# A change to a kernel

A Trainium2 kernel in raw Bass. Each change is traced through the code before it is run; then its result is given, and at the end why.

## The inputs

From the reference program:

~~~python
D_MODEL = 1024
BATCH = 1
SEQ = 128
DEPTH = 2
DEC_BATCH = 1
DEC_SEQ = 512
PAST_LEN = 128
GRID_W = 64
D_SSM = 1024
HEAD_DIM_SSM = 64
N_HEADS_SSM = D_SSM // HEAD_DIM_SSM
N_GROUPS_SSM = 4
D_STATE = 128
D_CONV = 5
SSD_CHUNK = 128
CONV_DIM = D_SSM + 2 * N_GROUPS_SSM * D_STATE
D_GMLP = 1024
N_GROUPS_GMLP = 8
GMLP_GROUP_DIM = D_GMLP // N_GROUPS_GMLP
GMLP_CHUNK = 128
IN_SIZES = (CONV_DIM, D_SSM, 2 * N_HEADS_SSM, D_GMLP, D_GMLP, D_GMLP, D_MODEL, D_MODEL)
D_IN = CONV_DIM + D_SSM + 2 * N_HEADS_SSM + 3 * D_GMLP + 2 * D_MODEL
EPS = 1e-6
kernel_name = 'hybrid_ssd_gmlp_diffusion_step'
_drawn_inputs = setup_inputs
def setup_inputs(seed: int = 0) -> dict:
    key = jax.random.key(seed)
    ks = jax.random.split(key, 24)
    nrm = jax.random.normal
    f32 = jnp.float32
    dt_lo = CONV_DIM + D_SSM
    dt_hi = dt_lo + 2 * N_HEADS_SSM
    w_in = nrm(ks[5], (DEPTH, D_MODEL, D_IN), f32) * D_MODEL ** -0.5
    w_in = w_in.at[:, :, dt_lo:dt_hi].multiply(0.1)
    dt_init = jnp.exp(jax.random.uniform(ks[8], (DEPTH, 2, N_HEADS_SSM), f32,
                                         np.log(1e-3), np.log(1e-1)))
    dt_bias = dt_init + jnp.log(-jnp.expm1(-dt_init))
    return {
        'x_prompt': nrm(ks[0], (BATCH, SEQ, D_MODEL), f32),
        'x_sample': nrm(ks[1], (DEC_BATCH, DEC_SEQ, D_MODEL), f32),
        'state_ssm': 0.5 * nrm(ks[2], (DEC_BATCH, DEPTH, 2, N_HEADS_SSM, HEAD_DIM_SSM, D_STATE), f32),
        'c': nrm(ks[3], (DEC_BATCH, D_MODEL), f32),
        'c_ctx': nrm(ks[4], (D_MODEL,), f32),
        'w_ada': nrm(ks[6], (DEPTH, D_MODEL, 3 * D_MODEL), f32) * 0.5 * D_MODEL ** -0.5,
        'b_ada': 0.01 * nrm(ks[7], (DEPTH, 3 * D_MODEL), f32),
        'norm_w': 1.0 + 0.1 * nrm(ks[9], (DEPTH, D_MODEL), f32),
        'w_in': w_in,
        'conv_w': nrm(ks[10], (DEPTH, D_CONV, CONV_DIM), f32) * D_CONV ** -0.5,
        'conv_b': 0.01 * nrm(ks[11], (DEPTH, CONV_DIM), f32),
        'dt_bias': dt_bias,
        'a_log': jnp.log(jax.random.uniform(ks[12], (DEPTH, 2, N_HEADS_SSM), f32, 1.0, 16.0)),
        'd_skip': 1.0 + 0.1 * nrm(ks[13], (DEPTH, N_HEADS_SSM), f32),
        'ssm_norm_w': 1.0 + 0.1 * nrm(ks[14], (DEPTH, D_SSM), f32),
        'w_out_m': nrm(ks[15], (DEPTH, D_SSM, D_MODEL), f32) * D_SSM ** -0.5,
        'sgu_ln_w': 1.0 + 0.1 * nrm(ks[16], (DEPTH, D_GMLP), f32),
        'sgu_ln_b': 0.1 * nrm(ks[17], (DEPTH, D_GMLP), f32),
        'w_sp': nrm(ks[18], (DEPTH, N_GROUPS_GMLP, GMLP_CHUNK, GMLP_CHUNK), f32) * GMLP_CHUNK ** -0.5,
        'b_sp': 1.0 + 0.1 * nrm(ks[19], (DEPTH, N_GROUPS_GMLP, GMLP_CHUNK), f32),
        'w_out_g': nrm(ks[20], (DEPTH, D_GMLP, D_MODEL), f32) * D_GMLP ** -0.5,
        'w_out': nrm(ks[21], (DEPTH, D_MODEL, D_MODEL), f32) * D_MODEL ** -0.5,
        'final_norm_w': 1.0 + 0.1 * nrm(ks[22], (D_MODEL,), f32),
    }
def setup_inputs(seed=0):
    import zlib
    import numpy as np
    out = dict(_drawn_inputs(seed))
    spreads = {}
    factors = {'conv_b': 2.886,
     'd_skip': 12.576,
     'sgu_ln_w': 5.518,
     'sgu_ln_b': 4.897,
     'b_sp': 5.325,
     'ssm_norm_w': 2.768}
    for name, (base, spread) in spreads.items():
        noise = np.random.default_rng([zlib.crc32(name.encode()), seed]).standard_normal(out[name].shape)
        drawn = base * np.exp(spread * noise) if base else spread * noise
        out[name] = __import__('jax').numpy.asarray(drawn.astype(out[name].dtype))
    for name, factor in factors.items():
        out[name] = (out[name] * factor).astype(out[name].dtype)
    return out
~~~

## The kernel

This version passes the check below. Parts that the changes do not touch are left out, as marked.

~~~python
from contextlib import ExitStack
import concourse.bass as bass
from concourse import mybir
P = 128
DEPTH, DM = 2, 1024
KC = DM // P
CTX, LAT = 128, 512
TOK = CTX + LAT
HALF = TOK // 2
GW, GH = 64, LAT // 64
NCH = TOK // P
NH, HD, NG = 16, 64, 4
# ... lines 13 to 33 left out
RAWT = NRAW = 3
DTG = 4
# ... lines 36 to 83 left out
XS_AT = {p + 1: j for j, p in enumerate(CONV_AT[8:])}
XG_AT = {p + 5: j for j, p in enumerate(CONV_AT[8:])}
# ... lines 86 to 98 left out
STANDS = sorted([(at, "a", n) for n, at in enumerate(A_AT) if n > 0]
                + [(PBB_AT, "pbb", 0)]
                + [(at, "sp", n) for n, at in enumerate(SP_AT)] + [(at, "b", n) for n, at in enumerate(B_AT)])
def stands(p):
    return [(at[1], what, n) for at, what, n in STANDS if at[0] == p]
JOBS_FIRST = [(0, q, h) for q in (1, 0) for h in (0, 1)]
NF = len(JOBS_FIRST)
# ... lines 106 to 113 left out
def order_act():
    out = [(8 * (T_UZ + n + 1), "uz", n) for n in range(16)] + [(8 * (T_G + 2 * j + 1), "glg", j) for j in range(8)]
    out += [(8 * p + k + 0.5, what, n) for (p, k), what, n in STANDS if p > T_UZ and what in ("a", "b")]
    out += [(8 * 25 + 4, "store", 7), (8 * 27 + 4, "root", 0), (8 * 27 + 1, "wsphi", 0)] + [(8 * p + k + 5, "yghi", j) for j, (p, k) in enumerate(SP_AT)]
    return [(what, n) for at, what, n in sorted(out)]
def order_dve():
    out = [(8 * (T_UZ + n + 1) + 1, "uz", n) for n in range(1, 16, 2)]
    out += [(8 * (T_G + 2 * j + 2) + 1, "og", j) for j in range(8)]
    out += [(8 * p + k - 1.5, "a", n) for n, (p, k) in enumerate(A_AT) if 7 <= n < NU]
    out += [(at, "bn", c) for c, at in enumerate(BN_AT)] + [(8 * 26 + 7.5, "var", 0), (8 * 27 + 5, "rv", 0),
# ... lines 124 to 126 left out
    for j, (p, k) in enumerate(SP_AT):
        out += [(8 * p + k + 4, "sp", j), (8 * p + k + 7, "yglo", j)]
    out += [(8 * p + k, "b", n) for n, (p, k) in enumerate(B_AT)]
# ... lines 130 to 142 left out
def build(nc, xT, wts, wada, cT, bada, normw, finalw, ssmw, convw, dtb, alog, dskip, lnw, lnb,
# ... lines 144 to 156 left out
    def place(name, shape, at, dt=F32):
        return nc.alloc_sbuf_tensor_at(name, shape, dt, offset=at)
# ... lines 159 to 163 left out
    ACTB = KC * TOK * 4
# ... lines 165 to 169 left out
    w_st = new("w_st", [P, 2, KC * P])
    w_hi = new("w_hi", [P, 2, KC * P], F32R)
    w_lo = new("w_lo", [P, 2, KC * P], F32R)
    r_v = region(ACTB)
    v_tok = place("v_tok", [P, KC, NCH, P], r_v)
    yg_hi = place("yg_hi", [P, KC, TOK], r_v, F32R)
    mg = place("mg", [P, KC, TOK], r_v)
    xf = place("xf", [P, KC, TOK], r_v)
    mh_lo = place("mh_lo", [P, KC, TOK], r_v, F32R)
    r_uz = region(KC * (TOK + 2) * 4)
    p_lo = place("p_lo", [P, KC, TOK + 2], r_uz, F32R)
# ... lines 181 to 187 left out
    xr = place("xr", [P, KC, TOK], r_x)
# ... lines 189 to 191 left out
    p_hi = place("p_hi", [P, KC, TOK + 2], r_bc, F32R)
# ... lines 193 to 197 left out
    xo = place("xo", [P, 2, PITCH], r_t + 20 * PITCH)
    scp = place("scp", [P, KC, 32], r_t + 20 * PITCH)
    dts = place("dts", [P, KC, 2, 32], r_t + 28 * PITCH)
    dmat = place("dmat", [P, 2, HPG, P], r_t)
    mmat = place("mmat", [P, 2, HPG, P], r_t + 8192)
    gdt = place("gdt", [P, 2, HPG, P], r_t + 12288)
    gm = place("gm", [P, 2, 2, P], r_t + 16384)
    yab = place("yab", [P, 2, GC], r_t + 18432)
    scan_tmp = place("scan_tmp", [P, DM], r_t + 4096)
    wsp_sb = place("wsp_sb", [P, 8, P], r_t + 8192)
    pbb = place("pbb", [P, 8, P], r_t + 12288)
    wsp_hi = place("wsp_hi", [P, 8, P], r_t, F32R)
    wsp_lo = place("wsp_lo", [P, 8, P], r_t + 4096, F32R)
    ones_r = place("ones_r", [P, P], r_t + 16384, F32R)
    ctx_st = place("ctx_st", [P, 2 * GC], r_t + 18432)
    r_wp = region(8 * DM)
# ... lines 214 to 220 stand in the diff
    xs = [place(f"xs{i}", [P, NCH, 4, 32], r_uz + (6 + i) * TOK * 4) for i in range(2)]
    xw = place("xw", [P, 2, 2, HPG, HD], r_c + 2 * TOK * 4)
    bs = [place(f"bs{g}", [P, NCH, 4, 32], r_uz + BS_ROW[g] * TOK * 4) for g in range(NG)]
    bt = [place(f"bt{g}", [P, NCH, P], r_uz + (1 + g) * TOK * 4) for g in range(NG)]
    dtx = place("dtx", [P, 4, NCH, 32], r_uz)
    cum_bc = [place(f"cum_bc{i}", [P, 2, HPG, P], at) for i, at in enumerate((r_t + 4096, r_c + 2 * TOK * 4))]
    r_a0, r_a1 = region(4096), region(4096)
    ada_row = place("ada_row", [P, 2, 512], r_a1)
    ada_acc = [place(f"ada_acc{i}", [P, 2, 512], at) for i, at in enumerate((r_a0, r_a1))]
    st_at = [r_r + i * 4096 for i in range(5)] + [r_wp, r_wp + 4096, r_a0]
    states = [place(f"states{i}", [P, DM], at) for i, at in enumerate(st_at)]
    tm = place("tm", [P, NCH, 64], r_a1)
    ex = place("ex", [P, 4, NCH, NH], r_a1 + 1280)
    ncf = place("ncf", [P, NCH, NH], r_a1 + 2560)
    ebs = place("ebs", [P, NCH, NH], r_a1 + 2880)
    r_cum = region(TOK * 4)
    cum_t = place("cum_t", [80, TOK], r_cum)
    r_ex = region(2 * GC * 4)
    ex_bc = [place(f"ex_bc{i}", [P, 2, GC], at) for i, at in enumerate((r_cum, r_ex))]
# ... lines 240 to 267 left out
    bsh = new("bsh", [P, RAWT + 1, 2])
    sel = new("sel", [P, 32])
    acc = [ctx.enter_context(nc.psum_tensor(f"acc{i}", [P, 2, 512], F32)) for i in range(2)]
    X = [ctx.enter_context(nc.psum_tensor(f"X{i}", [P, 512], F32)) for i in range(4)]
# ... lines 272 to 276 left out
    consts_in, consts_made, x_in = sem("consts_in"), sem("consts_made"), sem("x_in")
    norm_in, x_part = sem("norm_in"), [sem(f"x_part{i}") for i in range(KC // 2 - 1)]
    again_in = sem("again_in")
# ... lines 280 to 283 left out
    pre_in = [sem(f"pre_in{i}") for i in range(2 * NF)]
    row_mm, row_out, job_read = sem("row_mm"), sem("row_out"), sem("job_read")
# ... lines 286 to 313 left out
    dtw_in, dts_ready, dt_done = sem("dtw_in"), sem("dts_ready"), sem("dt_done")
# ... lines 315 to 326 left out
    TILE_SHIFT = X[1][:, HALF + 2:HALF + 2 + 2 * RAWT].rearrange("p (t v) -> p t v", t=RAWT)
# ... lines 328 to 350 left out
    def store_y(eng, n):
        part, (k0, k1) = [(part, ks) for part in range(len(LAST)) for ks in LAST_KS[part]][n]
        rows = slice(P * LAST[part][0], P * LAST[part][1])
        eng.dma_start(yT[:, k0:k1, rows], xr[:, k0:k1, rows]).then_inc(out_done, 16)
    block = ctx.enter_context(nc.Block())
    @block.sync
    def _(sp):
        def weight(t, slot):
            L, p = divmod(t, NT)
            at = L * (N_TILES) + weight_at(p)
            dst, src = w_st[:, slot, :], wts[at, :, :]
# ... lines 362 to 366 left out
        def half_weight(t, half):
            cols = slice(4 * P * half, 4 * P * (half + 1))
            sp.dma_start(w_st[:, t, cols], wts[weight_at(t), :, cols]).then_inc((w_half, w_landed)[half][t], 16)
# ... lines 370 to 377 left out
        def b_gather(L, g):
            sp.wait_ge(tile_done, L * NT + RAWT)
# ... lines 380 to 407 left out
        def first_x(i):
            k = slice(2 * i, 2 * i + 2)
            sp.dma_start(xr[:, k, :], xT[:, k, :]).then_inc(x_part[i] if i < len(x_part) else x_in, 16)
        sp.dma_start(c_sb[:, :, :], cT).then_inc(c_in, 16)
        first_ada(0)
        sp.dma_start(bada_sb[:, :, :], bada).then_inc(norm_in, 16)
        sp.dma_start(normw_sb[:, :, :], normw).then_inc(norm_in, 16)
        sp.dma_start(ea[:, :], alog).then_inc(norm_in, 16)
        half_weight(0, 0)
        first_x(0)
        first_x(1)
        half_weight(1, 0)
        first_ada(1)
        first_x(2)
        dt_weight(0)
        half_weight(0, 1)
        half_weight(1, 1)
        first_x(3)
        first_ada(2)
        sp.wait_ge(w_split, FIRST_SPLIT[0][-1])
# ... lines 428 to 441 stand in the diff
            if p in XG_AT:
                x_gather(L, XG_AT[p])
            if p == XG_LAST + 1:
                for half in xf_stored:
                    sp.wait_ge(half, 32 * KC // 2 * (L + 1))
                sp.dma_start(wsp_sb[:, :, :], wsp[L, :, :, :]).then_inc(wsp_in, 16)
                sp.dma_start(pbb[:, :, :].rearrange("p g n -> p (g n)"), bsp[L:L + 1, :].partition_broadcast(P))\
                    .then_inc(wsp_in, 16)
            j = (p - T_G - 5) // 2
            if 0 <= j < KC and p == T_G + 2 * j + 5:
                evacuated(sp, L * NT + T_G + 2 * j + 1)
                sp.dma_start(mga_dram[:, j, :], c_buf[(1, 4)[j % 2]][:, :]).then_inc(mga_out[j % 2], 16)
            if p == T_ZM + 1:
                sp.wait_ge(tile_done, L * NT + T_ZM)
                for half in xf_stored:
                    sp.wait_ge(half, 32 * KC // 2 * (L + 1))
                for i, k in enumerate((slice(0, KC // 2), slice(KC // 2, KC))):
# ... lines 459 to 479 left out
    def _(pool):
# ... lines 481 to 491 left out
        nc.gpsimd.affine_select(out=ident[:, :], in_=ident[:, :], compare_op=ALU.not_equal, fill=1.0,
                                base=0, pattern=[[-1, P]], channel_multiplier=1).then_inc(consts_made, 1)
# ... lines 494 to 499 left out
        def split_hi(slot, q):
            nc.gpsimd.tensor_copy(quarter(w_hi, slot, q), quarter(w_st, slot, q)).then_inc(s_pool, 1)
        def split_lo(slot, q, n):
            pool.wait_ge(s_pool, n)
            nc.gpsimd.tensor_tensor(quarter(w_lo, slot, q), quarter(w_st, slot, q), f(quarter(w_hi, slot, q)),
                                    ALU.subtract).then_inc(w_split, 1)
        base, made = own.n, 0
        for half in range(2):
            for slot in range(2):
                pool.wait_ge((w_half, w_landed)[half][slot], 16)
                for n in range(2):
                    cols = slice(2 * P * (2 * half + n), 2 * P * (2 * half + n + 1))
                    nc.gpsimd.tensor_copy(w_hi[:, slot, cols], w_st[:, slot, cols]).then_inc(s_pool, 1)
                for n in range(2):
# ... lines 514 to 516 left out
                    nc.gpsimd.tensor_tensor(w_lo[:, slot, cols], w_st[:, slot, cols], f(w_hi[:, slot, cols]),
# ... lines 518 to 527 left out
    def _(pe):
        mm = nc.tensor.matmul
# ... lines 530 to 533 left out
        def v_tile(t, part, ready=None, hooks=()):
# ... lines 535 to 539 left out
            if part == 0:
                if j > 0:
                    pe.wait_ge(v_made, 2 * L + j)
                if ready is not None:
                    pe.wait_ge(hpre_ready, 8 * (ready[2] + 1))
            step = 0
            for i in range(VKS):
                k = VKS * part + i
                pe.wait_ge(w_split, WQ * t + 3 + i)
                if ready is not None:
                    for r in ready[0:2]:
                        pe.wait_ge(r, 8 * ready[2] + k + 1)
                for c, out in outs:
# ... lines 553 to 558 left out
                    for n, (w, x) in enumerate(((w_hi, h_hi), (w_lo, h_hi), (w_hi, h_lo))):
                        last = mm(out.rearrange("p (t n) -> p t n", t=VT), x[:, k, P * c:P * (c + 1)],
                                  w[:, s, :].rearrange("p (t k n) -> p k t n", t=VT, n=P)[:, i, :, :],
                                  start=(k == 0 and n == 0), stop=(k == KC - 1 and n == 2))
                    step += 1
                    if step == VKS * NCH:
                        last.then_inc(tile_done, 1)
                    for at, hook in hooks:
                        if step == -(-at * VKS * NCH // KC):
                            hook()
        def tile(t, hi, lo, ready=None, hooks=(), more=0, ks=KS):
            acc_ready(t)
            for n, k in enumerate(ks):
                last = chunk(t, k, hi, lo, ready, more)
                if n == KC - 1:
                    last.then_inc(tile_done, 1)
                for at, hook in hooks:
                    if at == n + 1:
# ... lines 577 to 586 stand in the diff
                    n1 = HALF + hf * more
                    last = mm(a[:, hf, 0:n1], w[:, s, cols], x[:, k, hf * HALF:hf * HALF + n1],
                              start=(k == 0 and n == 0), stop=(k == KC - 1 and n == 2))
            return last
        def dt_part(L, half):
            sums = dt_sums(L)
            if half == 0 and L > 0:
                acc_ready(("dt", L))
            pe.wait_ge(dts_ready, 2 * L + half + 1)
            for hf, at, n, v in ((0, 0, CTX, 0), (0, CTX, HALF - CTX, 1), (1, 0, HALF, 1)):
                for j in range(DTG):
                    k = DTG * half + j
                    mm(sums[hf][32 * j:32 * j + 32, at:at + n], dts[:, k, v, :], xr[:, k, hf * HALF + at:hf * HALF + at + n],
                       start=(half == 0 and at == 0), stop=(half == 1 and hf == 0 and at > 0))
        def dt_shift(L):
            sums = dt_sums(L)
            for k in range(KC):
                j = k % DTG
                last = mm(sums[2][32 * j:32 * j + 32, :], dtw[:, k, :], mods[:, 3 * L, :, k],
# ... lines 606 to 615 stand in the diff
            def chunks(*tk):
                for t, k in tk:
                    last = chunk(t, k, p_hi, p_lo, ready)
                return last
            def shifts(half):
# ... lines 621 to 646 stand in the diff
                dt_shift(0)
            tile(2, p_hi, p_lo, ready=ready,
                 hooks=[(2, lambda: first_mm(3)), (4, lambda: first_tp(3)), (6, first_shifts), (8, last_shifts)])
        def job_mm(n):
            pe.wait_ge(sums_made, n)
            pe.wait_ge(job_read, NF + n - 1)
            sums = job_part[:, :, :].rearrange("p v (j b) -> p b v j", b=4)
            for b in range(4):
                last = mm(X[2][32 * b:32 * b + 32, 0:8].rearrange("p (v j) -> p v j", v=2), sel[:, :], sums[:, b, :, :],
                          start=True, stop=True)
            last.then_inc(ada_mm, 1)
        def keep_pace(n, bank=acc[0][:, 1, :]):
            for _ in range(n):
                mm(bank[:, 0:2 * P], ident[:, :], tri[:, :, :].rearrange("p d n -> p (d n)"), start=True, stop=True)
        def first_mm(n, ks=range(KC)):
            pe.wait_ge(sc_ready, 1)
            at = 4 * n
            if n >= 1:
                pe.wait_ge(job_read, n)
            for k in ks:
                j = k % DTG
                if j == 0:
                    pe.wait_ge(pre_in[(at + k // 2) // 2], 32)
                last = mm(job_rows(n)[32 * j:32 * j + 32, :], scp[:, k, :], ada_first(at + k // 2)[:, k % 2, :],
                          start=(k < DTG), stop=(k >= DTG))
            if k == KC - 1:
                last.then_inc(row_mm, 1)
        def first_tp(n):
            pe.wait_ge(row_out, n + 1)
            if n > 0:
                pe.wait_ge(job_read, n)
            for j in range(4):
                for b in range(4):
                    last = mm(X[2][32 * b:32 * b + 32, 0:8].rearrange("p (v j) -> p j v", v=2)[:, j, :],
# ... lines 681 to 684 left out
        def stat_mm(n):
            pe.wait_ge(ssq_ready, n + 1)
            for c in range(NCH):
                for b in range(4):
                    last = mm(X[0][32 * b:32 * b + 32, c:c + 1], tokens(ssq, c, b), ones[:, 0:1], start=True, stop=True)
            last.then_inc(stat_ready, 1)
        def last_tiles(t, hi, lo):
            for part, (c0, c1) in enumerate(LAST):
                rows = slice(P * c0, P * c1)
                for j in range(2):
# ... lines 695 to 697 left out
                    for at, k in enumerate(KS):
# ... lines 699 to 701 left out
                        for n, (w, x) in enumerate(((w_hi, hi), (w_lo, hi), (w_hi, lo))):
                            last = mm(a[:, part, 0:P * (c1 - c0)], w[:, s, cols], x[:, k, rows],
# ... lines 704 to 713 left out
        def first_sums(part):
            pe.wait_ge(ssq_ready, 2 * DEPTH + 1 + part)
            for c in range(*LAST[part]):
                for b in range(4):
                    last = mm(X[3 * part][32 * b:32 * b + 32, c:c + 1], tokens(ssq, c, b), ones[:, 0:1],
# ... lines 719 to 721 left out
        def last_sums(part):
            pe.wait_ge(sq_ready, 8 * 2 * DEPTH + KC + 2 * part)
            for c in range(*LAST[part]):
                for b in range(4):
                    last = mm(X[3 * part][32 * b:32 * b + 32, c:c + 1], tokens(c_buf[3], c, b), ones[:, 0:1],
# ... lines 727 to 740 left out
        def dt_transposes(L):
            pe.wait_ge(dtrow_ready, L + 1)
            for c in range(NCH):
                for b in range(4):
                    last = mm(X[2][32 * b:32 * b + 32, 32 * c:32 * (c + 1)], tokens(c_buf[0], c, b), sel[:, :],
                              start=True, stop=True)
            if L == 0:
                pe.wait_ge(hrows_ready, 1)
                for b in range(4):
                    last = mm(X[2][32 * b:32 * b + 32, 32 * NCH:32 * (NCH + 4)], ones[:, 0:32],
                              hrows[:, :, :].rearrange("p l h -> p (l h)"), start=True, stop=True)
            last.then_inc(tmT_ready, 1)
        def dt_cums2(L):
            pe.wait_ge(tm_ready, L + 1)
            pe.wait_ge(v_made, 2 * L + 1)
            for cols, w, terms in ((slice(0, 80), tri[:, 0, :], tm[:, :, 32:48]),
                                   (slice(80, 160), tri[:, 1, :], tm[:, :, 48:64]),
                                   (slice(160, 320), ones[:, :], tm[:, :, 32:64])):
                for b in range(4):
                    mm(X[3][32 * b:32 * b + 32, cols], tokens(w, 0, b), terms, start=True, stop=True)
            for c in range(NCH):
                rows = xcols((X[2], X[3][:, 320:320 + P]), c)
                for at, d, mask in ((0, 0, tri[:, 0, :]), (32, 1, tri[:, 1, :]), (64, 1, maskb[:, :])):
                    last = mm(rows[at:at + NH, :], tm[:, c, 32 + NH * d:32 + NH * (d + 1)], mask,
                              start=True, stop=True)
            last.then_inc(cum_mm, 1)
        def a_burst(L, a):
# ... lines 768 to 775 left out
            mm(X[3][:, cols], bt[g][:, c, :], xw[:, s, :, :, :].rearrange("p d h w -> p (d h w)")[:, cols],
               start=True, stop=True).then_inc(s_mm, 1)
        def b_burst(L, b):
# ... lines 779 to 781 left out
            if b >= 2:
# ... lines 783 to 788 left out
                if c > 0:
                    cg = bc[:, 4 + g, off:off + P]
                    for d in range(2):
                        for i in range(2):
                            cols = slice(g * GC + P * i, g * GC + P * (i + 1))
                            last = mm(X[u % 2][:, d * GC + P * i:d * GC + P * (i + 1)],
                                      states[2 * (c - 1) + d][:, cols], cg, start=True, stop=True)
            if b < NU:
# ... lines 797 to 802 left out
                last = mm(X[2][:, 0:P], bc[:, g, off:off + P], bc[:, 4 + g, off:off + P], start=True, stop=True)
            if b >= 3 and b % 2 == 1:
                pe.wait_ge(m_ready, base + b - 1)
                for s, u in enumerate((b - 3, b - 2)):
                    c, g = B_UNITS[u]
                    for h in range(HPG):
                        i, e = divmod(h, 2)
                        last = mm(X[3][HD * e:HD * (e + 1), GC * s + P * i:GC * s + P * (i + 1)],
# ... lines 811 to 813 left out
        def pbb_products(L):
# ... lines 815 to 818 left out
            for i in range(2):
                for w in (wsp_hi, wsp_lo):
                    last = mm(X[i][:, :], ones_r[:, :], w[:, 4 * i:4 * i + 4, :].rearrange("p g n -> p (g n)"),
                              start=w is wsp_hi, stop=w is wsp_lo)
            last.then_inc(pbb_mm, 1)
        def spatial(L, g):
# ... lines 825 to 829 left out
            for c in range(NCH):
                last = mm(xcols((X[0], X[1]), c), v_tok[:, g, c, :], wsp_sb[:, g, :],
                          start=True, stop=True)
            last.then_inc(sp_mm, 1)
        pe.wait_ge(consts_made, 1)
        pe.wait_ge(sel_ready, 1)
        keep_pace(4)
        first_mm(0, range(DTG))
        keep_pace(1)
        first_mm(0, range(DTG, KC))
        keep_pace(2)
        first_tp(0)
        keep_pace(4)
        for L in range(DEPTH):
# ... lines 844 to 853 left out
            else:
                pe.wait_ge(sh_ready, 2 * L)
                tile(T0, p_hi, p_lo, ready=(phi_ready, plo_ready, L), more=2,
                     hooks=[(4, lambda: stat_mm(2 * L)), (6, lambda: stat_bc(2 * L))])
                for half in range(2):
                    dt_part(L, half)
                dt_shift(L)
            for p in range(1 if L > 0 else RAWT, T_G):
                hooks = within(p)
                if p == (RAWT if L == 0 else 1):
                    hooks = [(6, lambda: dt_transposes(L))]
                raw_rows = p < RAWT
                rows, more = ((p_hi, p_lo), 2) if raw_rows else (h, 0)
                ready = (hhi_ready, h_ready, L) if RAWT <= p < RAWT + 3 else None
                if p in V_AT:
                    v_tile(T0 + p, V_AT.index(p) % VT, hooks=hooks, ready=ready)
                else:
                    tile(T0 + p, *rows, ready=ready, hooks=hooks, more=more)
                if p == CUMS_AT:
                    dt_cums2(L)
            for j in range(8):
                p = T_G + 2 * j
                tile(T0 + p, *h, hooks=within(p))
                tile(T0 + p + 1, yg_hi, yg_lo, ready=(yghi_ready, yg_ready, L) if j == 0 else None,
# ... lines 878 to 880 left out
            for p in range(T_M, T_OUT):
                if p in GLM_AT:
                    tile(T0 + p, *h, hooks=[(5, lambda: stat_mm(2 * L + 1))] if p == GLM_AT[1] else [])
                else:
                    tile(T0 + p, ym_hi, ym_lo, ready=(ymhi_ready, ym_ready, L) if p == OM_AT[0] else None,
# ... lines 886 to 888 left out
            for j in range(8):
# ... lines 890 to 893 left out
                tile(T0 + T_OUT + j, mh_hi, mh_lo, ready=(mhi_ready, mh_ready, L) if j == 0 else None,
# ... lines 895 to 899 left out
    def _(act):
# ... lines 901 to 913 left out
        def root(n):
            act.wait_ge(stat_ready, n + 1)
            A(rst[:, 0, :], X[0][:, 0:NCH], ACT.Sqrt, scale=1.0 / DM, bias=eps_sb[:, 0:1]).then_inc(root_ready, 1)
        def rs_copy(n):
            act.wait_ge(rbc_ready, n + 1)
            lat, ctx_rows = bc_banks(n)
            A(c_buf[4][:, CTX:TOK], lat[:, :], ACT.Copy)
            A(c_buf[4][:, 0:CTX], ctx_rows[:, 0:P], ACT.Copy).then_inc(rs_ready, 1)
        def warm_root():
            own.link(A(warm[:, :], eps_sb[:, :], ACT.Sqrt))
        def square(n, k, src):
            if k >= 2:
                act.wait_ge(sq_used, sq_base(n) + k - 1)
            elif n > 0:
                act.wait_ge(stat_ready, n)
            A(c_buf[2 + k % 2][:, :], src, ACT.Square).then_inc(sq_ready, 1)
        def final_weight(k, rows):
# ... lines 931 to 936 stand in the diff
                act.wait_ge(ada_mm, n - 1)
            A(ada_row[:, n % 2, :], job_rows(n), ACT.Copy).then_inc(row_out, 1)
        def first_p(k):
            act.wait_ge(amul_ready, k // (KC // 2) + 1)
            for v, cols in ((0, slice(0, CTX)), (1, slice(CTX, TOK))):
                last = A(p_hi[:, k, cols], xr[:, k, cols], ACT.Copy, scale=amul[:, 0, v, k:k + 1])
            last.then_inc(phi_ready, 1)
        row_copy(0)
        for k in range(KC // 2):
            if k % 2 == 0:
                act.wait_ge(x_part[k // 2], 16)
# ... lines 948 to 963 stand in the diff
            T0 = L * NT
            def h_high(k):
                act.wait_ge(hpre_ready, 8 * L + k + 1)
                for v, cols in ((0, slice(0, CTX)), (1, slice(CTX, TOK))):
                    last = A(h_hi[:, k, cols], h_pre[:, k, cols], ACT.Identity, bias=mods[:, 3 * L, v, k:k + 1])
                last.then_inc(hhi_ready, 1)
            def dt_exp():
                act.wait_ge(dte_arg, L + 1)
                A(dtx[:, 0, :, :], dtx[:, 0, :, :], ACT.Exp, scale=-1.0).then_inc(dte_ready, 1)
            def dt_log():
                act.wait_ge(dtu_ready, L + 1)
                A(dtx[:, 2, :, :], dtx[:, 1, :, :], ACT.Ln).then_inc(dtl_ready, 1)
            def raw_row(i):
                r = raw[:, i % 2, :]
                return r[:, PAD:PAD + CTX], r[:, PAD + LAT0:PAD + LAT0 + LAT]
            dt_row = c_buf[0][:, 0:CTX], c_buf[0][:, CTX:TOK]
            def raw_conv(p):
                evacuated(act, T0 + p)
                for n, (dst, src) in enumerate(pieces(halves(raw_buf(p, L)), *raw_row(p), L)):
                    last = A(dst, src, ACT.Identity, bias=bsh[:, p, min(n, 1):min(n, 1) + 1])
                last.then_inc(raw_ready, 1)
            if L == 0:
# ... lines 986 to 996 stand in the diff
                A(bsh[:, RAWT, :], sums[2], ACT.Identity, bias=dtb_sb[:, 0:1])
                A(bsh[:, 0:RAWT, :], TILE_SHIFT, ACT.Copy)
                for hf in range(2):
                    last = A(c_buf[0][:, hf * HALF:(hf + 1) * HALF], sums[hf], ACT.Copy)
                last.then_inc(dtrow_ready, 1)
# ... lines 1002 to 1009 stand in the diff
                h_high(0)
                act.wait_ge(pads_ready, L + 1)
                raw_conv(0)
                evacuated(act, ("dt", L))
                for n, (dst, src) in enumerate(pieces(halves(raw_buf("dt", L)), *dt_row, L)):
                    last = A(dst, src, ACT.Identity, bias=bsh[:, RAWT, min(n, 1):min(n, 1) + 1])
                last.then_inc(dtrow_ready, 1)
                for k in range(1, KC):
                    h_high(k)
            def a_copies(a):
                c, g = A_UNITS[a - 1]
                n = NU * L + a
                act.wait_ge(s_mm, n)
                cols = slice(g * GC, (g + 1) * GC)
                if c == 0:
# ... lines 1025 to 1057 left out
            for p in range(T_UZ):
                t = T0 + p
                if p >= RAWT:
                    act.wait_ge(tile_done, t + 1)
                if p in V_AT:
# ... lines 1063 to 1073 left out
                    if L > 0 and p == RAWT + 1:
# ... lines 1075 to 1134 left out
            for what, n in order_act():
# ... lines 1136 to 1143 left out
                elif what == "root":
# ... lines 1145 to 1202 left out
            for j in range(8):
# ... lines 1204 to 1208 left out
                square(2 * L + 1, j, c_buf[1][:, :])
                A(ym_hi[:, j, :], c_buf[1][:, :], ACT.Copy, scale=ssmw_sb[:, L, j:j + 1]).then_inc(ymhi_ready, 1)
            act.dma_start(xr[:, :, :], xT if L == 0 else x_mid).then_inc(x_in, 16)
# ... lines 1212 to 1214 left out
            for j in range(8):
# ... lines 1216 to 1224 left out
                if j == 0:
                    root(2 * L + 1)
# ... lines 1227 to 1233 left out
            warm_root()
            for j in range(8):
                if L == DEPTH - 1 and j == 7:
                    continue
                if L == DEPTH - 1 and j == 6:
                    act.wait_ge(sq_used, sq_base(2 * DEPTH) + KC - 2)
                    for part, (c0, c1) in enumerate(LAST):
                        rows = slice(P * c0, P * c1)
                        for i in range(2):
                            n = 2 * part + i
                            act.wait_ge(last_out, n + 1)
                            A(c_buf[2 + i][:, rows], xr[:, j + i, rows], ACT.Square).then_inc(sq_ready, 1)
# ... lines 1246 to 1255 left out
                square(2 * L + 2, j, xr[:, j, :])
# ... lines 1257 to 1259 left out
                if L < DEPTH - 1:
                    act.wait_ge(amul_ready, L + 3)
                    for v, cols in ((0, slice(0, CTX)), (1, slice(CTX, TOK))):
                        last = A(p_hi[:, j, cols], xr[:, j, cols], ACT.Copy, scale=amul[:, L + 1, v, j:j + 1])
                    last.then_inc(phi_ready, 1)
                    if j == 6:
                        act.wait_ge(job_read, 10)
                        A(p_hi[:, :, TOK:TOK + 2], mods[:, 3 * (L + 1), :, :].rearrange("p v k -> p k v"), ACT.Copy)\
                            .then_inc(sh_ready, 1)
            if L < DEPTH - 1:
                act.dma_start(x_mid, xr[:, :, :]).then_inc(x_stored, 16)
    @block.vector
    def _(dve):
# ... lines 1273 to 1300 left out
        def column_sums(job):
# ... lines 1302 to 1304 left out
            if job > 1:
                dve.wait_ge(ada_mm, NF + job - 1)
            nc.vector.tensor_reduce(job_part[:, :, :], turned.rearrange("p (v b r) -> p v b r", v=2, r=32), AXX, ALU.add)\
                .then_inc(sums_made, 1)
        def job_out(n):
# ... lines 1310 to 1313 left out
            TT(mods[:, 3 * L + q, :, cols], total,
               bada_sb[:, 3 * L + q, cols].unsqueeze(1).broadcast_to([P, 2, 4]), ALU.add).then_inc(job_read, 1)
            dve.wait_ge(job_read, n + 1)
            if q == 1 and (n < NF or hf == 1):
                k0, k1 = (4 * hf, 4 * hf + 4) if n < NF else (0, KC)
                STT(out=amul[:, L, :, k0:k1], in0=mods[:, 3 * L + 1, :, k0:k1], scalar=1.0,
                    in1=normw_sb[:, L, k0:k1].unsqueeze(1).broadcast_to([P, 2, k1 - k0]),
                    op0=ALU.add, op1=ALU.mult).then_inc(amul_ready, 1)
                dve.wait_ge(amul_ready, hf + 1 if n < NF else 3)
        def add_square(n, k):
            dve.wait_ge(sq_ready, 8 * n + k + 1)
            src = c_buf[2 + k % 2][:, :]
            ins = nc.vector.tensor_copy(ssq[:, :], src) if k == 0 else TT(ssq[:, :], ssq[:, :], src, ALU.add)
            if k < KC - 1:
                ins.then_inc(sq_used, 1)
                dve.wait_ge(sq_used, sq_base(n) + k + 1)
            else:
                ins.then_inc(ssq_ready, 1)
# ... lines 1332 to 1334 left out
        dve.wait_ge(consts_made, 1)
# ... lines 1336 to 1342 left out
        own.link(TS(sc[:, 1, :, :], sc[:, 1, :, :], 0.5, None, ALU.mult))
        nc.vector.tensor_copy(scp[:, :, 0:2], sc[:, 1, :, :]).then_inc(sc_ready, 1)
        def first_low(k):
            dve.wait_ge(phi_ready, k + 1)
            for v, cols in ((0, slice(0, CTX)), (1, slice(CTX, TOK))):
                last = STT(out=p_lo[:, k, cols], in0=xr[:, k, cols], scalar=amul[:, 0, v, k:k + 1],
                           in1=f(p_hi[:, k, cols]), op0=ALU.mult, op1=ALU.subtract)
            last.then_inc(plo_ready, 1)
        dve.wait_ge(norm_in, 48)
        job_out(0)
        for k in range(KC // 2):
            first_low(k)
        for k in range(KC // 2):
            add_square(0, k)
        def dt_scaled(L, k0, k1):
            dve.wait_ge(dtw_in, 16 * (L + 1))
# ... lines 1359 to 1373 stand in the diff
        for at in (32, 64):
            nc.vector.memset(hrows[at:2 * at, 2:4, :], 0.0)
        for L in range(DEPTH):
            T0 = L * NT
            for at in (0, PAD + CTX, RAW - PAD):
                last = nc.vector.memset(raw[:, :, at:at + PAD], 0.0)
            last.then_inc(pads_ready, 1)
            SEG = ((0, slice(0, CTX), X[1][:, 0:CTX]), (1, slice(CTX, TOK), X[0][:, 0:LAT]))
            if L == 0:
                SEG = ((0, slice(0, CTX), c_buf[4][:, 0:CTX]), SEG[1])
            def h_low(k):
                dve.wait_ge(hhi_ready, 8 * L + k + 1)
                for v, cols, r in SEG:
                    last = STT(out=h_lo[:, k, cols], in0=h_pre[:, k, cols], scalar=mods[:, 3 * L, v, k:k + 1],
                               in1=f(h_hi[:, k, cols]), op0=ALU.add, op1=ALU.subtract)
                last.then_inc(h_ready, 1)
            def before(k):
                for v, cols, r in SEG:
                    last = STT(out=h_pre[:, k, cols], in0=xr[:, k, cols], scalar=amul[:, L, v, k:k + 1],
                               in1=r, op0=ALU.mult, op1=ALU.mult)
                last.then_inc(hpre_ready, 1)
            def unscaled(p):
                t = ("dt", L) if p == "dt" else T0 + p
                if p == "dt":
                    dve.wait_ge(dt_done, L + 1)
                else:
                    dve.wait_ge(tile_done, t + 1)
                cols = acc_of(t)[:, 1, HALF:HALF + 2]
                if p == "dt":
                    TS(bsh[:, RAWT, :], cols, dtb_sb[:, L:L + 1], None, ALU.add)
                elif L > 0:
                    nc.vector.tensor_copy(bsh[:, p, :], cols)
                if p == 1 and L > 0:
                    dve.wait_ge(raw_ready, NRAW * L + 1)
                if p == 2 and L > 0:
                    dve.wait_ge(dtrow_ready, L + 1)
                if p == 2 and L == 0:
                    dve.wait_ge(dt_done, 1)
                free(t, TT(halves(raw_buf(p, L)), acc_of(t)[:, :, 0:HALF], halves(c_buf[4]), ALU.mult))
            if L == 0:
                dve.wait_ge(rbc_ready, 1)
                dve.wait_ge(rs_ready, 1)
# ... lines 1416 to 1427 stand in the diff
                    TS(hrows[0:32, 2 + d, :], ident[0:32, 0:32], ea[:, d:d + 1], None, ALU.mult)
                dve.wait_ge(dtrow_ready, 1)
                for v in range(2):
                    last = TS(hrows[:, v, :], sel[:, :], bsh[:, RAWT, v:v + 1], None, ALU.mult)
# ... lines 1432 to 1439 stand in the diff
                dve.wait_ge(rbc_ready, 2 * L + 1)
                dve.wait_ge(rs_ready, L + 1)
                before(0)
                unscaled(0)
                for k in range(1, 5):
                    before(k)
                unscaled("dt")
                for k in range(5, KC):
                    before(k)
                for k in range(4):
                    h_low(k)
                unscaled(1)
                for k in range(4, KC):
                    h_low(k)
                unscaled(2)
            e, u, lu, dtv = (dtx[:, i, :, :] for i in range(4))
# ... lines 1456 to 1726 left out
            for j in range(8):
# ... lines 1728 to 1751 left out
                add_square(2 * L + 1, j)
# ... lines 1753 to 1760 left out
            for j in range(8):
# ... lines 1762 to 1776 left out
                if p in JOB_AT[L]:
                    job_out(NF - 1 + JOB_AT[L][p])
# ... lines 1779 to 1783 left out
            dve.wait_ge(x_in, 16 * (L + 2))
            for j in range(8):
# ... lines 1786 to 1790 left out
                for v, cols, src in ((0, slice(0, CTX), acc_of(t)[:, 0, 0:CTX]),
                                     (1, slice(CTX, n0), acc_of(t)[:, 0, CTX:HALF]),
                                     (1, slice(n0, TOK), acc_of(t)[:, 1, 0:HALF])):
                    last = STT(out=xr[:, j, cols], in0=src, scalar=mods[:, 3 * L + 2, v, j:j + 1],
                               in1=xr[:, j, cols], op0=ALU.mult, op1=ALU.add)
                free(t, last)
                if T_OUT + j - 1 in JOB_AT[L]:
                    job_out(NF - 1 + JOB_AT[L][T_OUT + j - 1])
# ... lines 1799 to 1801 left out
                add_square(2 * L + 2, j)
                if L < DEPTH - 1:
                    dve.wait_ge(phi_ready, 8 * (L + 1) + j + 1)
                    for v, cols in ((0, slice(0, CTX)), (1, slice(CTX, TOK))):
                        last = STT(out=p_lo[:, j, cols], in0=xr[:, j, cols], scalar=amul[:, L + 1, v, j:j + 1],
                                   in1=f(p_hi[:, j, cols]), op0=ALU.mult, op1=ALU.subtract)
                    last.then_inc(plo_ready, 1)
                    if j == 6:
                        dve.wait_ge(sh_ready, 2 * L + 1)
                        TT(p_lo[:, :, TOK:TOK + 2], mods[:, 3 * (L + 1), :, :].rearrange("p v k -> p k v"),
                           f(p_hi[:, :, TOK:TOK + 2]), ALU.subtract).then_inc(sh_ready, 1)
                        dt_scaled(L + 1, 0, KC)
        t = DEPTH * NT - 2
        def last_evac(j, v, part, cols):
            n, at = cols.stop - cols.start, cols.start - P * LAST[part][0]
            k = KC - 2 + j
            return STT(out=xr[:, k, cols], in0=acc_of(t + j)[:, part, at:at + n],
                       scalar=mods[:, 3 * DEPTH - 1, v, k:k + 1], in1=xr[:, k, cols], op0=ALU.mult, op1=ALU.add)
# ... lines 1820 to 1823 left out
        def last_scale(part, n):
            (c0, c1), (k0, k1) = LAST[part], LAST_KS[part][n]
            rows = slice(P * c0, P * c1)
            dve.wait_ge(fw_ready, k1 if k1 <= KC - 2 else k1 + 2 * part)
            TT(xr[:, k0:k1, rows], xr[:, k0:k1, rows],
               X[1 + part][:, 0:P * (c1 - c0)].unsqueeze(1).broadcast_to([P, k1 - k0, P * (c1 - c0)]), ALU.mult)\
# ... lines 1830 to 1909 left out
~~~

## The check

Each version is built for the chip and then run in the instruction-level simulator with its race detector on. The run must end, and the outputs must be finite and agree with the reference within bounds. A version can fail by a data race, a semaphore race, a deadlock, NaN or inf, wrong values, a read of memory that it has not written, or a refusal by the build. The simulator fills memory that was never written with NaN and refuses most reads of bytes that still belong to an earlier tile.

## Change 1, to the kernel above

~~~diff
--- before.py
+++ after.py
@@ -214,7 +214,7 @@
     ada_st = place("ada_st", [P, 2, 2, 512], r_wp)
     ada_pre = [place(f"ada_pre{n}", [P, 2, 512], at) for n, at in
                enumerate([r_h + 4096 * i for i in range(4)] + [r + 4096 * i for r in (r_v, r_r) for i in range(5)])]
-    w_again = place("w_again", [P, 2, KC * P], r_v)
+    w_again = place("w_again", [P, RAWT, KC * P], r_v)
     r_c = region(5 * TOK * 4)
     c_buf = [place(f"c_buf{i}", [P, TOK], r_c + i * TOK * 4) for i in range(5)]
     dtw = place("dtw", [P, KC, 32], r_c + TOK * 4)
@@ -428,14 +428,12 @@
         weight(2, 0)
         first_ada(3)
         sp.wait_ge(row_mm, 2)
-        for t in range(2):
+        for t in range(RAWT):
             sp.dma_start(w_again[:, t, :], wts[weight_at(t), :, :]).then_inc(again_in, 16)
         load_consts()
         for t in range(3, DEPTH * NT):
             L, p = divmod(t, NT)
             sp.wait_ge(w_split, WQ * (t - 1))
-            if t == 4:
-                sp.wait_ge(dt_done, 1)
             weight(t, t % 2)
             for g in BG_AT.get(p, ()):
                 b_gather(L, g)
@@ -577,10 +575,11 @@
                         hook()
         def split_in(t, k):
             pe.wait_ge(w_split, WQ * t + k % WQ + 1 if t > 1 else FIRST_SPLIT[t][k // 2])
-        def chunk(t, k, hi, lo, ready=None, more=0):
+        def chunk(t, k, hi, lo, ready=None, more=0, passes=range(3)):
             a, s, cols = acc_of(t), t % 2, slice(k * P, (k + 1) * P)
             split_in(t, k)
-            for n, (w, x) in enumerate(((w_hi, hi), (w_lo, hi), (w_hi, lo))):
+            for n in passes:
+                w, x = ((w_hi, hi), (w_lo, hi), (w_hi, lo))[n]
                 if ready is not None and n != 1:
                     pe.wait_ge(ready[n // 2], 8 * ready[2] + k + 1)
                 for hf in range(2):
@@ -606,10 +605,9 @@
                           start=False, stop=(k >= DTG))
             last.then_inc(dt_done, 1)
         def tile_shift(t, half):
-            w = w_again[:, t, :] if t < 2 else w_st[:, t % 2, :]
             for k in range(KC // 2 * half, KC // 2 * (half + 1)):
                 for b in range(4):
-                    mm(TILE_SHIFT[32 * b:32 * b + 32, t, :], w[:, P * k + 32 * b:P * k + 32 * (b + 1)],
+                    mm(TILE_SHIFT[32 * b:32 * b + 32, t, :], w_again[:, t, P * k + 32 * b:P * k + 32 * (b + 1)],
                        mods[:, 0, :, k], start=False, stop=False)
         def opening():
             ready = (phi_ready, plo_ready, 0)
@@ -621,26 +619,30 @@
                 pe.wait_ge(job_read, 3 + half)
                 for t in range(RAWT):
                     tile_shift(t, half)
-            chunks((0, 0), (0, 1), (1, 0), (1, 1), (0, 2), (1, 2))
+            for passes in (range(2), range(2, 3)):
+                for k in range(2):
+                    chunk(0, k, p_hi, p_lo, ready, passes=passes)
+            chunks((1, 0), (1, 1), (0, 2))
             first_mm(1)
-            chunks((0, 3))
+            chunks((1, 2))
             first_tp(1)
-            chunks((1, 3))
+            chunks((0, 3), (1, 3))
             dt_part(0, 0)
-            keep_pace(2, X[0])
+            keep_pace(1, X[0])
             chunks((0, 4), (0, 5), (1, 4))
+            dt_part(0, 1)
             stat_mm(0)
-            dt_part(0, 1)
+            first_mm(2, range(DTG))
             stat_bc(0)
-            first_mm(2, range(DTG))
             chunks((0, 6))
             chunks((0, 7)).then_inc(tile_done, 1)
             first_mm(2, range(DTG, KC))
-            chunks((1, 5), (1, 6))
+            chunks((1, 5))
             first_tp(2)
+            chunks((1, 6))
             chunks((1, 7)).then_inc(tile_done, 1)
             def first_shifts():
-                pe.wait_ge(again_in, 32)
+                pe.wait_ge(again_in, 16 * RAWT)
                 shifts(0)
             def last_shifts():
                 shifts(1)
@@ -931,6 +933,8 @@
             A(xr[:, k, rows], xr[:, k, rows], ACT.Copy, scale=finalw_sb[:, k:k + 1]).then_inc(fw_ready, 1)
         act.wait_ge(c_in, 16)
         A(sc[:, 0, :, :], c_sb[:, :, :], ACT.Tanh, scale=0.5).then_inc(ct_ready, 1)
+        act.wait_ge(consts_made, 1)
+        warm_root()
         def row_copy(n):
             act.wait_ge(row_mm, n + 1)
             if n >= 2:
@@ -948,16 +952,18 @@
             first_p(k)
         for k in range(KC // 2):
             square(0, k, xr[:, k, :])
-        warm_root()
+        act.wait_ge(x_part[2], 16)
+        square(0, 4, xr[:, 4, :])
         row_copy(1)
-        for k0 in (4, 6):
-            act.wait_ge(x_part[2] if k0 == 4 else x_in, 16)
-            for k in (k0, k0 + 1):
-                square(0, k, xr[:, k, :])
-            first_p(k0)
-            if k0 == 6:
-                root(0)
-            first_p(k0 + 1)
+        square(0, 5, xr[:, 5, :])
+        first_p(4)
+        first_p(5)
+        act.wait_ge(x_in, 16)
+        square(0, 6, xr[:, 6, :])
+        square(0, 7, xr[:, 7, :])
+        first_p(6)
+        first_p(7)
+        root(0)
         rs_copy(0)
         row_copy(2)
         for L in range(DEPTH):
@@ -986,11 +992,13 @@
                 act.wait_ge(norm_in, 48)
                 A(ea[:, :], ea[:, :], ACT.Exp).then_inc(ea_ready, 1)
                 act.wait_ge(job_read, 3)
-                for k in range(3):
+                for k in range(2):
                     h_high(k)
                 row_copy(3)
-                h_high(3)
-                act.wait_ge(job_read, NF)
+                for k in range(2, KC):
+                    if k == KC // 2:
+                        act.wait_ge(job_read, NF)
+                    h_high(k)
                 act.wait_ge(consts_in, 16 * 6)
                 act.wait_ge(dt_done, 1)
                 sums = dt_sums(0)
@@ -1002,8 +1010,6 @@
                 act.wait_ge(pads_ready, 1)
                 act.wait_ge(dtrow_ready, 1)
                 raw_conv(0)
-                for k in range(4, KC):
-                    h_high(k)
             else:
                 root(2 * L)
                 rs_copy(2 * L)
@@ -1359,15 +1365,15 @@
             for v in range(2):
                 last = TT(dts[:, k0:k1, v, :], dtw[:, k0:k1, :], per_head(amul[:, L, v, k0:k1], 32), ALU.mult)
             last.then_inc(dts_ready, (k1 - k0) // DTG)
+        add_square(0, 4)
         dt_scaled(0, 0, DTG)
         job_out(1)
-        for k in (4, 5):
-            add_square(0, k)
+        add_square(0, 5)
         first_low(4)
+        first_low(5)
         dt_scaled(0, DTG, KC)
-        first_low(5)
-        for k in (6, 7):
-            add_square(0, k)
+        add_square(0, 6)
+        add_square(0, 7)
         first_low(6)
         rstd(0)
         first_low(7)
@@ -1416,12 +1422,14 @@
                 before(0)
                 before(1)
                 unscaled(0)
+                before(2)
                 job_out(2)
-                for k in range(2, KC):
+                for k in range(3, KC):
                     before(k)
+                unscaled(1)
+                h_low(0)
                 job_out(3)
-                unscaled(1)
-                for k in range(4):
+                for k in range(1, KC):
                     h_low(k)
                 dve.wait_ge(ea_ready, 1)
                 for d in range(DEPTH):
@@ -1432,8 +1440,6 @@
                 last.then_inc(hrows_ready, 1)
                 dve.wait_ge(consts_in, 16 * 6)
                 own.link(TS(convw_sb[:, :, :, :], convw_sb[:, :, :, :], 0.5, None, ALU.mult))
-                for k in range(4, KC):
-                    h_low(k)
                 unscaled(2)
             else:
                 rstd(2 * L)
~~~

### Trace

1. Hunks in order.
- `w_again` grows from 2 to `RAWT` = 3 slots at `r_v`.
- Sync loads three tiles into it after `row_mm` 2 and drops the `dt_done` wait at `t == 4`.
- `chunk` gains `passes`.
- `tile_shift` reads only `w_again`.
- `opening` is reordered: tile 0's third pass is split off, `dt_part(0, 1)` moves ahead of `stat_mm(0)`, `first_mm(2, ...)` moves ahead of `stat_bc(0)`, and the wait becomes `again_in` 48.
- ACT: `warm_root` moves to the front. Squares 4 to 7, `first_p` 4 to 7, `row_copy(1)` and `root(0)` are reordered. The `h_high` calls are regrouped around `row_copy(3)`.
- DVE: `add_square`, `first_low`, `dt_scaled`, `unscaled(1)`, `job_out(2)`, `job_out(3)` and `h_low` are reordered.

2. Space of `w_again`. Three slots of 4096 bytes are 12288, inside `region(ACTB)` = 8*640*4 = 20480. `again_in` reaches 16*3 = 48 and the PE waits `16 * RAWT` = 48, the full count.

3. Does slot 2 of `w_again` (bytes 8192 to 12287 of `r_v`) overwrite ada rows still wanted? `ada_pre[4..8]` lie at `r_v`, so slot 2 is `ada_pre[6]`. The sync queue waits only `row_mm` 2, so pieces 0 to 7 have been read. If `ada_first(i)` is `ada_pre[i]`, this is piece 6 and free. If the first two pieces are in `ada_st`, it is piece 8, which `first_mm(2)` reads later. The body of `ada_first` is left out, so this stays possible and unproved.

4. Dropped `dt_done` wait. It kept `w_st` slot 0 (tile 2) intact for `tile_shift(2, ...)`. That read now goes to `w_again[:, 2]`. The Pool's own reads of `w_st` are covered by `w_split >= WQ * (t - 1)`. Nothing printed needs the removed wait.

5. `chunk` with `passes`. For tile 0, k = 0 and 1 first run n = 0 and 1, then n = 2. `start` is true only at k == 0 and n == 0, once per `hf`, and `a[:, hf, ...]` takes one bank per `hf`. The later n = 2 adds to set bits. The third pass still waits `ready[1]`, which is `plo_ready`, at k + 1. `stop` falls at k = 7, n = 2. The sum is the same apart from rounding order.

6. Can the new order block? The ACT order is square 4, `row_copy(1)`, square 5, `first_p` 4 and 5, squares 6 and 7, `first_p` 6 and 7, `root(0)`. `row_copy(1)` needs `row_mm` 2 from `first_mm(1)`, whose wait is `job_read` 1 from `job_out(0)`. Square 5 needs `sq_used` 4 from `add_square(0, 3)`. `first_p(4)` needs `amul_ready` 2 from `job_out(1)`, which needs `first_tp(1)`, which needs `row_out` 2. Square 7 needs `sq_used` 6 from `add_square(0, 5)`, which precedes `first_low(4)` on DVE. `root(0)` needs `stat_mm(0)`, which follows `dt_part(0, 1)` and its `dts_ready` 2, and DVE issues that before `add_square(0, 6)`. No cycle appears.

7. What orders the reads of `dt_part(0, 1)`? With half = 1, `k = DTG * half + j` runs 4, 5, 6, 7, and the moving operand is `xr[:, k, hf * HALF + at:...]`. Its only wait is `pe.wait_ge(dts_ready, 2 * L + half + 1)`, that is `dts_ready >= 2`. The rows come from `first_x`: `first_x(2)` writes k = 4, 5 and increments `x_part[2]`; `first_x(3)` writes k = 6, 7 and increments `x_in` by 16. The question is whether `dts_ready` 2 implies `x_in` 16.

8. DVE before `dt_scaled(0, DTG, KC)` now runs `add_square(0, 4)`, `dt_scaled(0, 0, DTG)`, `job_out(1)`, `add_square(0, 5)`, `first_low(4)` and `first_low(5)`. The strongest ACT facts among them are `sq_ready` 6 and `phi_ready` 6. ACT gives both before it reaches `act.wait_ge(x_in, 16)`, since square 5, `first_p(4)` and `first_p(5)` stand above that wait. `dt_scaled` itself waits `dtw_in`, another DMA. So `dts_ready` 2 carries `x_part[2]` but not `x_in`.

9. Does the PE learn of `x_in` another way? Before `dt_part(0, 1)` it has run chunks up to (0, 5) and (1, 4), which wait `phi_ready` and `plo_ready` up to 6. `w_split` depends on `w_half` and `w_landed`, and `pre_in` on the ada loads. `row_out` 2 comes from `row_copy(1)`, also above the `x_in` wait. `dt_weight(0)`, the half weights and `first_x(3)` share the sync queue, but `dt_weight(0)` and the half weights are issued before `first_x(3)`, so their counts say nothing of its data; the Trainium skill (DMA: Bandwidth & Descriptors) also states that completion is not FIFO per issuing engine and that only the full count shows that all data landed. Nothing printed closes the question.

10. In the former order `stat_mm(0)` stood first. It waits `ssq_ready >= 1`, given by `add_square(0, 7)`, which waits `sq_ready` 8 from `square(0, 7, ...)`, after ACT's `x_in` wait. That chain was the cover for `xr[:, 6:8, :]`. The reorder puts `dt_part(0, 1)` ahead of it. The matmuls for k = 6 and 7 therefore read `xr` unordered against the DMA of `first_x(3)`.

11. `first_mm(2, range(DTG))` ahead of `stat_bc(0)`: it waits `job_read` 2, given by `job_out(1)`. The definitions of `job_rows` and `bc_banks` are left out. The former order issued it right after `stat_bc(0)` without a printed wait for the broadcast's reader, so a shared bank is unlikely but not settled.

12. ACT's `warm_root` reads `eps_sb` after `consts_made` 1. Which instructions precede that increment is partly left out. It only writes `warm`.

13. The tail. `h_high(4)` waits `job_read` 4 from `job_out(3)`, which stands after `h_low(0)` and needs `hhi_ready` 1, given before `row_copy(3)`. `job_out(3)` needs `first_tp(3)` in tile 2, whose accumulator is freed by `unscaled(0)`. `hrows` waits `dtrow_ready` 1, which ACT gives after all `h_high` calls and `dt_done`; the PE reaches `dt_done` in tile 2's last hooks. No cycle. `unscaled(2)` still waits `dt_done`.

14. Weighing. The unordered read of `xr[:, 6:8, :]` by `dt_part(0, 1)` stands on printed lines and does not depend on the schedule, since no happens-before path exists. It falls in the opening of layer 0. The `w_again` slot 2 overlap would be a race too, but rests on a hidden mapping. The forecast is a data race on `xr` between the `first_x(3)` DMA and the matmuls of `dt_part(0, 1)`.

Verdict before the run: it fails with a data race (chance of passing: 8 in 100).

### Result

The version failed with a data race.

~~~text
RaceCondition: Single-core race (core 0)
READ(xr_66) without proper synchronization with prior op WRITE(xr_66) that updates x_in to 16, but this READ only waited on x_in >= 0. The prior op is SDMA packets on HWDGE queue of SP (qSPDynamicHW) engines 0,1,2,3,4,5,6,7,8,9,10,11,12,13,14,15 (#20 on engine 0).
Prior Instruction I-196 :  SP DMACopy out=[dt.float32@xr_66_set+3840:[[5120, 128], [1, 1280]]] in=[dt.float32@in_xT_set+3840:[[5120, 128], [1, 1280]]] queue=qSPDynamicHW mode=Copy oob_is_err=True cce_op=AluOpType.bypass single_packet=False ant_dge_precooked=True  update:S[x_in]+=16
Current Instruction I-1179 :  PE Matmult out=[dt.float32@X3_set+32768:[[512, 32], [1, 128]]] in=[dt.float32@xr_66_set+3840:[[5120, 128], [1, 128]], dt.float32@dts_76_set+384:[[512, 128], [1, 32]]] start_tensor_calc=False stop_tensor_calc=False tile_size=(128, 32) tile_position=(0, 64) 
~~~

## Trying a fix

Steps 7 to 10 found this fault. `xr_66` at offset 3840 is 6 * 640, row 6: I-196 is the load of `first_x(3)`, which raises `x_in`; I-1179, at `tile_position=(0, 64)`, is k = 6 of the early `dt_part(0, 1)`. A `x_in` count of 16 before it keeps the new order.

~~~diff
--- before.py
+++ after.py
@@ -631,4 +631,5 @@
             keep_pace(1, X[0])
             chunks((0, 4), (0, 5), (1, 4))
+            pe.wait_ge(x_in, 16)
             dt_part(0, 1)
             stat_mm(0)
~~~

The count of 16 shows that rows 6 and 7 have landed. `first_x(3)` is queued before the sync queue's first printed wait, so the PE wait should not close a cycle. The next `x_in` increment comes from ACT's reload after the layer's later PE work, hence after this wait. The risks left are ones the first fault may hide: slot 2 of `w_again` over an ada row still wanted, the earlier `first_mm(2, ...)`, and the dropped `dt_done` wait. They look less likely than a pass. Chance of passing: 80 in 100.

The patched version passed the check.

The run confirms that the PE's wait orders `first_x(3)` before the reads; the patched version was not run on a chip. The patch cures the fault and keeps the reorder. It gives up one overlap: the first two matmuls of `dt_part(0, 1)`, k = 4 and 5 of its first column range, need only rows already covered, yet also wait for rows 6 and 7; the later ones of k = 4 and 5 stand behind k = 6 and 7 on the queue anyway. The wait could stand inside `dt_part` instead, ahead of k = 6. No run tested the other hunks alone.

## Why change 1 failed

The deciding rule is in the Trainium skill's page DMA: Bandwidth & Descriptors: a DMA's data is known to have landed only at its semaphore's full count. In the passing kernel that count reached `dt_part(0, 1)` through `stat_mm(0)`, whose `ssq_ready` 1 came after ACT's `x_in` wait. A chip is exposed too: if the load is late, the dt sums take stale `xr` rows. That was not run.

The trace in hindsight. The forecast was right, by the right cause. Steps 7 to 10 decided it and hold. Steps 3, 11 and 12 stayed open on left-out lines. The patched version keeps the same third `w_again` slot, the same `first_mm(2, range(DTG))` order and the same early `warm_root()`, so its pass settles those doubts for the simulator only. It also bears out the finding of no cycle in steps 6 and 13.

To carry over. When instructions are moved ahead of another block on their engine's queue, list every DMA-written operand and check that the waits left in front still lead to that DMA's full count; here the overtaken `stat_mm(0)` carried the only printed path to `x_in`.
